# A change to a kernel

A Trainium2 kernel in raw Bass. Each change is traced through the code before it is run; then its result is given, and at the end why.

## The inputs

From the reference program:

~~~python
D_MODEL = 1024
BATCH = 1
SEQ = 256
DEPTH = 2
HEAD_DIM = 64
A_HEADS = D_MODEL // 256
A_VDIM = 2 * HEAD_DIM
A_QK_WIDTH = A_HEADS * 2 * HEAD_DIM
A_V_WIDTH = A_HEADS * A_VDIM
B_HEADS = D_MODEL // 128
B_WIDTH = B_HEADS * HEAD_DIM
IN_WIDTH = 2 * A_QK_WIDTH + A_V_WIDTH + 3 * B_WIDTH
MIX_WIDTH = A_V_WIDTH + B_WIDTH
D_FF = 2816
GRID_W = 64
NA_ROWS = 8
NA_COLS = 16
POOL_WINDOWS = (2, 4, 8, 16)
POOL_GROUPS = 4
POOL_GROUP_DIM = D_MODEL // POOL_GROUPS
ROPE_THETA = 10000.0
Q_BLOCK = 128
EPS = 1e-6
N_MOD = 9
N_EVEN = (DEPTH + 1) // 2
N_ODD = DEPTH // 2
NEG_INF = -1e30
kernel_name = "hybrid_diffattn_natten_pool_macaron_adaln"
_drawn_inputs = setup_inputs
def setup_inputs(seed: int = 0) -> dict:
    key = jax.random.key(seed)
    ks = jax.random.split(key, 17)
    def nrm(k, shape, s):
        return jax.random.normal(k, shape, jnp.float32) * s
    return {
        "x": nrm(ks[0], (BATCH, SEQ, D_MODEL), 1.0),
        "c": nrm(ks[1], (BATCH, D_MODEL), 1.0),
        "ada_w": nrm(ks[2], (DEPTH, D_MODEL, N_MOD * D_MODEL), 0.02),
        "ada_b": nrm(ks[3], (DEPTH, N_MOD * D_MODEL), 0.02),
        "norm_g": 1.0 + nrm(ks[4], (DEPTH, 3, D_MODEL), 0.02),
        "ff_w13": nrm(ks[5], (DEPTH, 2, D_MODEL, 2 * D_FF), D_MODEL ** -0.5),
        "ff_w2": nrm(ks[6], (DEPTH, 2, D_FF, D_MODEL), D_FF ** -0.5),
        "w_in": nrm(ks[7], (N_EVEN, D_MODEL, IN_WIDTH), D_MODEL ** -0.5),
        "w_out": nrm(ks[8], (N_EVEN, MIX_WIDTH, D_MODEL), MIX_WIDTH ** -0.5),
        "a_qk_norm": 1.0 + nrm(ks[9], (N_EVEN, 2, HEAD_DIM), 0.02),
        "a_lambda": nrm(ks[10], (N_EVEN, 4, HEAD_DIM), 0.1),
        "a_subln": 1.0 + nrm(ks[11], (N_EVEN, A_VDIM), 0.02),
        "b_qk_norm": 1.0 + nrm(ks[12], (N_EVEN, 2, HEAD_DIM), 0.02),
        "b_rpb": nrm(ks[13], (N_EVEN, B_HEADS, 2 * NA_ROWS - 1, 2 * NA_COLS - 1), 0.1),
        "pool_w": nrm(ks[14], (N_ODD, POOL_GROUPS, POOL_GROUP_DIM, POOL_GROUP_DIM), POOL_GROUP_DIM ** -0.5),
        "pool_b": nrm(ks[15], (N_ODD, D_MODEL), 0.02),
        "pool_scale": 1.0 + nrm(ks[16], (N_ODD, D_MODEL), 0.1),
    }
def setup_inputs(seed=0):
    import zlib
    import numpy as np
    out = dict(_drawn_inputs(seed))
    spreads = {}
    factors = {'norm_g': 5.25,
     'a_qk_norm': 8.0,
     'a_lambda': 4.857,
     'a_subln': 35.273,
     'b_qk_norm': 8.0,
     'b_rpb': 25.105,
     'pool_b': 54.131,
     'pool_scale': 3.188}
    for name, (base, spread) in spreads.items():
        noise = np.random.default_rng([zlib.crc32(name.encode()), seed]).standard_normal(out[name].shape)
        drawn = base * np.exp(spread * noise) if base else spread * noise
        out[name] = __import__('jax').numpy.asarray(drawn.astype(out[name].dtype))
    for name, factor in factors.items():
        out[name] = (out[name] * factor).astype(out[name].dtype)
    return out
~~~

## The kernel

This version passes the check below. Parts that the changes do not touch are left out, as marked.

~~~python
import math
from contextlib import ExitStack
import numpy as np
import concourse.bass as bass
from concourse import mybir
P = 128
D = 1024
SEQ = 256
TT = SEQ // P
KT = D // P
DFF = 2816
NC = DFF // P
NMOD = 9
HD = 64
A_HEADS = 4
B_HEADS = 8
GRID_W = 64
ROWS = SEQ // GRID_W
NA_ROWS, NA_COLS = 8, 16
EPS = 1e-6
NEG = -1e30
LAM0 = 0.8 - 0.6 * math.exp(0.0)
SCALE = HD ** -0.5
WINDOWS = (2, 4, 8, 16)
F32 = mybir.dt.float32
F32R = mybir.dt.float32r
ACT = mybir.ActivationFunctionType
ALU = mybir.AluOpType
AX = mybir.AxisListType
FFN_PAIR = [0, 19, 30, 42]
WIN_PAIR, WOUT_PAIR, POOL_PAIR = 11, 17, 41
ADA_RING = 4
SUB_OF_FFN = [0, 2, 3, 5]
MIX_Y_BANK = (4, 2)
PAIRS = NC // 2
LAST = PAIRS - 1
VECTORS = (0, 1, 2, 3, 4, 6, 7, 5, 8, 9, 10, 15, 16, 11, 13, 12, 14, 17)
ADA_FIRST = [2, 8, 13, 17]
ADA_COUNT = [{3: 5, 4: 5, 5: 6, 6: 6, 7: 6, 8: 6, 9: 6}, {p: 5 for p in range(2, 10)},
             {p: 4 for p in range(2, 10)}, {2: 4, 3: 4}]
ACC_IN_XN = (1, 3, 5, 9, 11, 13, 15)
# ... lines 42 to 49 stand in the diff
HLO = [0, 16, 40, 56, 72, 80]
HLO_MIX = 32
HHI = {0: 0, 1: 16, 2: 32, 3: 48, 5: 64}
HALVED = [(s, t) for s in range(1, 7) for t in range(TT)]
RS_AT = [0, 2, 9, 11, 13, 15]
POOL_BANK = [6, 7, 4, 5]
WIN_COLS = [0, 1, 3, 4, 2, 5]
WIN_SEGS = ("qa", "ka", "qb", "kb", "va", "vb")
PIECES = 2 * (FFN_PAIR[3] + PAIRS)
OWN_SLOTS, SLOTS = 4, 7
MIX_PIECES = range(2 * WIN_PAIR, 2 * FFN_PAIR[1])
POOL_PIECES = range(2 * POOL_PAIR, 2 * POOL_PAIR + 2)
RING_PIECES = range(2 * FFN_PAIR[3], 2 * FFN_PAIR[3] + 2)
BIAS_OVER = 2 * WOUT_PAIR - 1
ARENA_BUSY = [range(0), range(18, 2 * FFN_PAIR[1]), range(76, 2 * FFN_PAIR[3])]
def plan_slots():
    slot, before, last = [], [], [-1] * SLOTS
    for n in range(PIECES):
        if n in RING_PIECES:
            slot.append(SLOTS + n - RING_PIECES[0])
            before.append(POOL_PIECES[0] - 2)
            continue
        if n < 2 * FIRST:
            slot.append(n)
            before.append(-1)
            last[n] = n
            continue
        for busy in ARENA_BUSY:
            if n in busy:
                end = [busy[-1]] * (SLOTS - OWN_SLOTS)
                if busy[0] == ARENA_BUSY[1][0]:
                    end[0] = end[1] = BIAS_OVER
                last[OWN_SLOTS:] = [max(v, end[i] + i / 10) for i, v in enumerate(last[OWN_SLOTS:])]
        own = any(n in busy for busy in ARENA_BUSY)
        i = min(range(OWN_SLOTS if own else SLOTS), key=lambda i: last[i])
# ... lines 85 to 110 left out
def first_pair(g):
    return next((f, p) for f in range(4) for p in range(PAIRS) if (g, 0) in ada_in_pair(f, p))
# ... lines 113 to 122 left out
def summed_tiles(q):
    return [j for j in range(KT) if j not in PE_TILES[q]]
def tiles_summed(q):
    return sum(len(summed_tiles(i)) for i in range(q))
# ... lines 127 to 130 left out
def u_done_count(f, p):
    return (PAIRS + 1) * f + p
# ... lines 133 to 138 left out
def pair_bank(f, p):
    return 0 if (f, p) == (0, 2) else 4 + 2 * ((PAIRS * f + p) % 2)
def turn_bank(f, p):
    return 4 + 2 * ((PAIRS * f + p) % 2)
def spare_bank(f, p):
    return 4 + 2 * ((PAIRS * f + p + 1) % 2)
# ... lines 145 to 160 left out
def build_program(nc, x_in, c_col, ada_w, ada_bT, norm_gT, ff_w13, ff_w2, w_in, w_out, a_qk_norm,
# ... lines 162 to 164 left out
    with ctx:
# ... lines 166 to 169 left out
        def sb_with_alias(name, shape, alias, alias_shape, skip=0):
            at = (nc.sbuf_base + 31) // 32 * 32
            return sb(name, shape), nc.alloc_sbuf_tensor_at(alias, alias_shape, F32R, offset=at + 4 * skip)
# ... lines 173 to 203 left out
        modc = sb("modc", [P, 2 * NMOD, KT])
# ... lines 205 to 207 left out
        acol = sb("acol", [P, 6, KT])
# ... lines 209 to 244 left out
        x_mod = xn[:, :, :].rearrange("p t n -> p (t n)").rearrange("p (j n) -> p j n", j=KT)
# ... lines 246 to 249 left out
        def turned_pair(q, kk):
            return x_turned[:, 2 * q + kk, :]
# ... lines 252 to 265 left out
        raw2_in = [sem(f"raw2_in{i}") for i in range(4)]
        w13_t0, rope_in, uT_done = sem("w13_t0"), sem("rope_in"), sem("uT_done")
        first_in = [sem(f"first_in{i}") for i in range(2 * QUARTERS)]
        unit_in = [sem(f"unit_in{i}") for i in range(FIRST * QUARTERS)]
        unit_hi, unit_lo, x_copied = sem("unit_hi"), sem("unit_lo"), sem("x_copied")
# ... lines 271 to 277 left out
        first_used, first_acol, first_mod = sem("first_used"), sem("first_acol"), sem("first_mod")
        ada_used, mod_ps, mod_red, mod_done = sem("ada_used"), sem("mod_ps"), sem("mod_red"), sem("mod_done")
# ... lines 280 to 339 left out
        def _(sp):
# ... lines 341 to 353 left out
            def load_piece(n):
                if n in RING_PIECES:
                    sp.wait_ge(ada_used, ada_count(16, KT - 1))
                elif BEFORE[n] >= 0:
                    sp.wait_ge(unit_used, BEFORE[n] + 1)
                if n in (BIAS_OVER + 5, BIAS_OVER + 6):
                    sp.wait_ge(biased, B_HEADS)
                src = piece_src(n)
                raw = unit_src(n)[0]
                if len(src.shape) == 4:
                    dst = raw.rearrange("p (h k c) -> p h k c", h=2, k=4)
                else:
                    dst = raw.rearrange("p (k c) -> p k c", k=4)
                sp.dma_start(dst, src).then_inc(raw13_in[SLOT[n]], 16)
            loaded = [2 * FIRST]
            def load_until(n):
                while loaded[0] < PIECES and BEFORE[loaded[0]] <= n:
                    load_piece(loaded[0])
                    loaded[0] += 1
            def load_w2(f, q):
                n = NC * f + q
                if n >= 4:
                    sp.wait_ge(w2_used, n - 3)
                sp.dma_start(raw2[:, n % 4, :], w2_v[f][:, q, :]).then_inc(raw2_in[n % 4], 16)
            def load_bias(t, half, rk):
                rq = 2 * t + half
                off = (rk - rq + NA_ROWS - 1) * (2 * NA_COLS - 1) + NA_COLS - GRID_W
                src = bass.AP(tensor=b_rpb.tensor, offset=off,
                              ap=[[1, GRID_W], [(2 * NA_ROWS - 1) * (2 * NA_COLS - 1), B_HEADS], [1, GRID_W]])
                sp.dma_start(bias[half * 64:half * 64 + 64, t, :, rk, :], src).then_inc(bias_in, 16)
            def load_first(q):
                for a in range(2):
                    for v in range(2):
                        c0 = v * D + 256 * q
                        sp.dma_start(first_ada[q][:, 4 * a:4 * a + 4, v, :], ada_v[0][:, 4 * a:4 * a + 4, c0:c0 + 256]
                                     ).then_inc(first_in[2 * q + a], 16)
            def load_unit(q, i):
                n, c0 = FIRST * (q // 2) + i, 256 * FIRST_ORDER[i]
                sp.dma_start(unit_of(unit_src(n)[0], q), w13_v[0][:, :, 2 * q:2 * q + 2, c0:c0 + 256]
                             ).then_inc(unit_in[FIRST * q + i], 16)
            sp.dma_start(x[:, 0, :], x_v[:, 0, :]).then_inc(x_in_sem, 16)
            sp.dma_start(x[:, 1, :], x_v[:, 1, :]).then_inc(x_in_sem, 16)
            for q in range(2):
                load_first(q)
                for i in range(FIRST):
# ... lines 399 to 420 stand in the diff
                    if (f, p) == (0, 5):
                        sp.wait_ge(hlo_done, HLO[0] + 16)
                        sp.dma_start(rope[:, :, :, :], rope_cs).then_inc(rope_in, 16)
                        sp.dma_start(lamb[:, :, :].rearrange("p a b -> p (a b)"), row_bcast(a_lambda, 4 * HD)
                                     ).then_inc(rope_in, 16)
                        sp.dma_start(exch[:, :], exchange).then_inc(small_in, 16)
                        sp.dma_start(gnorm[:, :, :].rearrange("p a b -> p (a b)"), row_bcast(a_qk_norm, 2 * HD)
                                     ).then_inc(small_in, 16)
                        sp.dma_start(bnorm[:, :], b_qk_normT).then_inc(small_in, 16)
                        sp.dma_start(subln[:, :], bass.AP(tensor=a_subln.tensor, offset=a_subln.offset,
                                                          ap=[[1, P], [1, 1]])).then_inc(small_in, 16)
# ... lines 432 to 438 stand in the diff
                        load_w2(f + 1, 0)
                        load_w2(f + 1, 1)
                    if f == 0 and p >= PAIRS - 2:
                        sp.wait_ge(unit_used, last_in((4, 5), MIX_PIECES[0]) + 1)
                        for i in range(2 * ROWS):
                            load_bias(p - PAIRS + 2, i // ROWS, i % ROWS)
                if f == 0:
                    for n in MIX_PIECES:
                        load_until(n)
                if f == 2:
                    for n in POOL_PIECES:
                        load_until(n)
            sp.wait_ge(x_done, 2 * 5 + 1)
            sp.dma_start(out_v[:, 0, :], x[:, 0, :]).then_inc(out_sem, 16)
            sp.wait_ge(x_half, x_half_count(6, 1))
            sp.dma_start(out_v[:, 1, 0:512], x[:, 1, 0:512]).then_inc(out_sem, 16)
            sp.wait_ge(x_done, 2 * 5 + 2)
            sp.dma_start(out_v[:, 1, 512:D], x[:, 1, 512:D]).then_inc(out_sem, 16)
            sp.wait_ge(out_sem, 48)
        @block.gpsimd
        def _(pool):
            def ada_vector(g, first=0, last=KT):
                layer, v = divmod(VECTORS[g], NMOD)
                for j in range(first, last):
                    n = KT * g + j
                    if n >= 2 * KT + ADA_RING:
                        pool.wait_ge(ada_used, ada_count(*divmod(n - ADA_RING, KT)))
                    elif n == 2 * KT:
                        pool.wait_ge(first_used, tiles_summed(QUARTERS))
                        pool.wait_ge(mod_ps, QUARTERS)
                    pool.dma_start(ada[:, j % ADA_RING, :], ada_v[layer][:, j, v * D:(v + 1) * D]
                                   ).then_inc(ada_in[j % ADA_RING], 16)
            nc.gpsimd.memset(neg_half[:, :], -0.5).then_inc(half_set, 1)
            def rms(width, wait_sem, wait_at, cols, tmp_at, plus, to):
                pool.wait_ge(wait_sem, wait_at)
                if width == 1:
                    nc.gpsimd.tensor_scalar(rstd[:, to], ss[:, cols], plus, EPS, ALU.add, ALU.add
                                            ).then_inc(rstd_tmp, 1)
                else:
                    nc.gpsimd.tensor_scalar(rstd[:, to], ss[:, cols], 1.0 / width, EPS, ALU.mult, ALU.add
                                            ).then_inc(rstd_tmp, 1)
                pool.wait_ge(rstd_tmp, tmp_at)
# ... lines 481 to 523 left out
            nc.gpsimd.tensor_tensor(e_sq2, e0, e0, ALU.mult).then_inc(esq_done, 1)
            pool.wait_ge(esq_done, 1)
            nc.gpsimd.tensor_scalar(e_sq[:, 1, :], e_sq[:, 0, :], EPS, 0.0, ALU.mult, ALU.add).then_inc(esq_done, 1)
# ... lines 527 to 529 left out
            nc.gpsimd.tensor_tensor(rstd[:, 0:8], ss[:, 0:8], e_sq[:, 1, :], ALU.add).then_inc(rstd_tmp, 1)
# ... lines 531 to 542 left out
            for n, src in enumerate((pool_b, pool_scale)):
# ... lines 544 to 554 left out
        def _(act):
# ... lines 556 to 575 left out
            def norm_out(s, t, first=0, last=KT):
                g = NMOD * (s // 3) + 3 * (s % 3)
                act.wait_ge(acol_done, s)
                for j in range(first, last):
                    if j % 4 == 0:
                        act.wait_ge(xT_done, 4 * (s - (s == 5)) + 2 * t + j // 4 + 1)
                    nc.scalar.activation(h32[:, t, j, :], ps[:, norm_bank(s, t) + j // 4, (j % 4) * P:(j % 4) * P + P],
                                         ACT.Identity, bias=modc[:, g, j:j + 1], scale=acol[:, s, j:j + 1]
# ... lines 584 to 608 left out
            def gate_start(g):
# ... lines 610 to 612 left out
                else:
                    act.wait_ge(mod_ps, columns_summed(before))
# ... lines 615 to 627 left out
            def u_high(f, p):
                act.wait_ge(uT_done, u_done_count(f, p + 1))
                pair = PAIRS * f + p
# ... lines 631 to 633 left out
            def w2_high(Q):
                act.wait_ge(raw2_in[Q % 4], 16 * (Q // 4 + 1))
# ... lines 636 to 643 left out
            def u_high_tile(f, t):
                act.wait_ge(uT_done, u_done_count(f, LAST + t + 1))
                act.wait_ge(w2_used, NC * f + NC - 4)
                u_hi = u_split(PAIRS * f + LAST)[0].rearrange("p (q n) -> p q n", q=2)[:, :, t * P:(t + 1) * P]
                nc.scalar.activation(u_hi, ps[:, pair_bank(f, LAST) + t, 0:256].rearrange("p (q n) -> p q n", q=2),
                                     ACT.Copy).then_inc(uhi_done, 1)
            def ffn(f):
                Q0, n0 = NC * f, 2 * FFN_PAIR[f]
# ... lines 652 to 681 left out
                if f < 3:
                    split_hi(n0 + 2 * PAIRS)
                w2_high(Q0 + NC - 3)
# ... lines 685 to 687 left out
                w2_high(Q0 + NC - 2)
                silu_tile(f, 0)
                w2_high(Q0 + NC - 1)
                u_high_tile(f, 0)
                if f < 3:
                    split_hi(n0 + 2 * PAIRS + 1)
# ... lines 694 to 696 left out
                    split_hi(RING_PIECES[0])
                silu_tile(f, 1)
                if f < 2:
                    norm_out(s, 0, 0, 4)
                u_high_tile(f, 1)
                if f < 2:
                    norm_out(s, 0, 4, 8)
                if f == 2:
                    split_hi(RING_PIECES[1])
                if f < 3:
                    norm_squares(s, 1, 0)
                    norm_squares(s, 1, 1)
                if f == 2:
                    for half in range(2):
                        gate_copy(4, half, half)
            act.dma_start(cond[:, :], c_col).then_inc(cond_done, 16)
            act.dma_start(ident[:, :], identity).then_inc(ident_in, 16)
            act.dma_start(adab[:, :, :], ada_bT).then_inc(adab_in, 16)
            act.dma_start(ngT[:, :, :], norm_gT).then_inc(adab_in, 16)
            act.wait_ge(cond_done, 16)
            nc.scalar.activation(cond[:, :], cond[:, :], ACT.Silu).then_inc(cond_done, 1)
            act.wait_ge(adab_in, 32)
            act.wait_ge(ident_in, 16)
            def unit_high(q, i):
                n, u = FIRST * (q // 2) + i, FIRST * q + i
                act.wait_ge(unit_in[u], 16)
                if n >= 4:
                    act.wait_ge(unit_used, n - 3)
                src, (hi, _) = unit_src(n)
                nc.scalar.activation(unit_rows(hi, q), unit_rows(src, q), ACT.Copy).then_inc(unit_hi, 1)
            def first_high(q):
                act.wait_ge(first_acol, q + 1)
                act.wait_ge(x_copied, q + 1)
                for kk in range(2):
# ... lines 731 to 737 stand in the diff
            norm_squares(0, 0)
            norm_squares(0, 1)
            for q in range(QUARTERS):
                act.wait_ge(xT_done, q + 1)
                nc.scalar.activation(x_turned[:, 2 * q:2 * q + 2, :].rearrange("p j n -> p (j n)"),
                                     ps[:, TURN_BANK[q], :], ACT.Copy).then_inc(x_copied, 1)
            for q in range(QUARTERS):
                unit_high(q, 0)
                unit_high(q, 1)
                if q:
                    unit_high(q, 2)
                first_high(q)
                if q == 0:
                    unit_high(q, 2)
            silu(0, 0)
            w2_high(0)
            w2_high(1)
            silu(0, 2)
            u_high(0, 0)
            silu(0, 1)
            w2_high(2)
            u_high(0, 1)
            split_hi(2 * FIRST)
            w2_high(3)
            split_hi(2 * FIRST + 1)
            gate_start(2)
            w2_high(4)
            ffn(0)
            split_hi(2 * WIN_PAIR + 2)
            norm_out(1, 1)
            def win_evac(w, tiles=range(TT)):
                seg = WIN_SEGS[w]
                for t in tiles:
                    if seg[0] == "v":
# ... lines 772 to 923 left out
        def _(dve):
# ... lines 925 to 937 left out
            def u_mul(f, p):
# ... lines 939 to 944 left out
                V.tensor_tensor(u_of(f, p)[:, :, :], s_of(f, p)[:, :, :], ps[:, z:z + 2, 256:512], ALU.mult
                                ).then_inc(u_done, 1)
            def u_low(f, p):
                dve.wait_ge(uhi_done, u_done_count(f, p + 1))
                u_hi, u_lo = u_split(PAIRS * f + p)
                V.tensor_tensor(u_lo[:, :], ps[:, turn_bank(f, p), :], u_hi[:, :].bitcast(F32), ALU.subtract
                                ).then_inc(ulo_done, 1)
            def u_mul_tile(f, t):
                dve.wait_ge(silu_done, u_done_count(f, LAST + t + 1))
                dve.wait_ge(uT_done, u_done_count(f, LAST))
                V.tensor_tensor(u_buf[:, t, :], s_buf[:, t, :], ps[:, pair_bank(f, LAST) + t, 256:512], ALU.mult
                                ).then_inc(u_done, 1)
            def u_low_tile(f, t):
                dve.wait_ge(uhi_done, u_done_count(f, LAST + t + 1))
                u_hi, u_lo = (v.rearrange("p (q n) -> p q n", q=2)[:, :, t * P:(t + 1) * P]
                              for v in u_split(PAIRS * f + LAST))
                V.tensor_tensor(u_lo, ps[:, pair_bank(f, LAST) + t, 0:256].rearrange("p (q n) -> p q n", q=2),
                                u_hi.bitcast(F32), ALU.subtract).then_inc(ulo_done, 1)
            def ada_tile(g, j):
                w = ada_weights(dve, g, j)
                dst = acc_of(g)
                if j == 0:
                    if g >= 2 and not is_row(g):
                        before = acc_before(g)
                        if is_gate(before):
                            dve.wait_ge(gate_ps, 2 * gate_of(before) + 2)
                        else:
                            dve.wait_ge(mod_ps, columns_summed(before))
                    if g in (3, 9):
                        dve.wait_ge(xT_done, {3: 4, 9: 12}[g])
                    if is_row(g):
                        if g == POOL_SHIFT:
                            dve.wait_ge(row_bias, KT)
                        else:
                            dve.wait_ge(gate_bias, KT * (gate_of(g) + 1))
                        V.scalar_tensor_tensor(dst, w, cond[:, 0:1], dst, ALU.mult, ALU.add).then_inc(ada_used, 1)
                    else:
                        V.tensor_scalar(dst, w, cond[:, 0:1], None, ALU.mult).then_inc(ada_used, 1)
                else:
                    dve.wait_ge(ada_used, ada_count(g, j) - 1)
                    V.scalar_tensor_tensor(dst, w, cond[:, j:j + 1], dst, ALU.mult, ALU.add
                                           ).then_inc(ada_used, 1)
            def first_tile(q, j):
                w = first_weights(dve, q, j).rearrange("p v n -> p (v n)")
                dst = acc[:, q % 2 * 512:q % 2 * 512 + 512]
                at = summed_tiles(q).index(j)
                if at == 0:
                    if q >= 2:
                        dve.wait_ge(mod_ps, q - 1)
                    V.tensor_scalar(dst, w, cond[:, j:j + 1], None, ALU.mult).then_inc(first_used, 1)
                else:
                    dve.wait_ge(first_used, tiles_summed(q) + at)
                    V.scalar_tensor_tensor(dst, w, cond[:, j:j + 1], dst, ALU.mult, ALU.add).then_inc(first_used, 1)
            def first_columns(q):
                c = slice(2 * q, 2 * q + 2)
                dve.wait_ge(mod_ps, q + 1)
                V.tensor_tensor(modc[:, 0:2, c], ps[:, SUM_BANK, 4 * q:4 * q + 4].rearrange("p (v k) -> p v k", v=2),
                                adab[:, 0:2, c], ALU.add).then_inc(mod_red, 1)
                dve.wait_ge(mod_red, q + 1)
# ... lines 1004 to 1009 stand in the diff
                V.tensor_tensor(hT_lo[:, both, :], x_mod[:, both, :], hT_hi[:, both, :].bitcast(F32), ALU.subtract
                                ).then_inc(hlo_done, 4)
            def unit_low(q, i):
                n = FIRST * (q // 2) + i
                dve.wait_ge(unit_hi, FIRST * q + i + 1)
                src, (hi, lo) = unit_src(n)
                V.tensor_tensor(unit_rows(lo, q), unit_rows(src, q), unit_rows(hi, q).bitcast(F32), ALU.subtract
                                ).then_inc(unit_lo, 1)
            def sum_low(g):
                dve.wait_ge(sum_hi, splits_before(g) + 1)
                V.tensor_tensor(acc_low(g), acc_of(g), xn_r[:, 1, :].bitcast(F32), ALU.subtract).then_inc(sum_lo, 1)
            def mod_half(g, half, bank):
                n, v = columns_before(g), VECTORS[g]
                dve.wait_ge(mod_ps, 2 * n + half + 1)
                V.tensor_reduce(mraw[:, 0, 4 * half:4 * half + 4], ps[:, bank, :].rearrange("p (k n) -> p k n", n=P),
                                AX.X, ALU.add).then_inc(mod_red, 1)
                if half:
                    dve.wait_ge(mod_red, 2 * n + 2)
                    V.tensor_tensor(modc[:, v:v + 1, :], mraw[:, 0:1, :], adab[:, v:v + 1, :], ALU.add
                                    ).then_inc(mod_done, 1)
            def mod_out(g):
                for half in range(2):
                    mod_half(g, half, MOD_BANK + half)
            def make_acol(s):
                g = NMOD * (s // 3) + 3 * (s % 3)
                dve.wait_ge(mod_done, ACOL_AT[s])
                V.scalar_tensor_tensor(acol[:, s, :], modc[:, g + 1, :], 1.0, ngT[:, s, :], ALU.add, ALU.mult
                                       ).then_inc(acol_done, 1)
            def residual(s, t, sem_, at, part=None):
                dve.wait_ge(gate_ready, 2 * s)
                dve.wait_ge(sem_, at)
                yb = MIX_Y_BANK[t] if s == 2 else 2 * t
                c, b0, b1 = slice(0, D), yb, yb + 2
                if part is not None:
                    c, b0, b1 = slice(part * D // 2, (part + 1) * D // 2), yb + part, yb + part + 1
                g = pool_gate if s == 5 else gate[:, :]
                V.tensor_tensor(xn[:, t, c], ps[:, b0:b1, :].rearrange("p b n -> p (b n)"), g[:, c], ALU.mult
# ... lines 1047 to 1049 left out
                V.tensor_tensor(x[:, t, c], x[:, t, c], xn[:, t, c], ALU.add
                                ).then_inc(x_half if part == 0 else x_done, 1)
            xt_n = [0]
            def norm_scale(s, t):
                dve.wait_ge(rstd_done, RS_AT[s] + t + 1)
                V.tensor_scalar(xn[:, t, :], x[:, t, :], rstd[:, t:t + 1], None, ALU.mult).then_inc(xn_done, 1)
            def pool_scaled(t, part=None):
# ... lines 1057 to 1062 left out
                V.tensor_tensor(xn[:, t, c], x[:, t, c], scale_row[:, c], ALU.mult).then_inc(h_tmp, 1)
            def pool_shifted(t, part=None):
# ... lines 1065 to 1067 left out
                V.scalar_tensor_tensor(xn[:, t, c], xn[:, t, c], rstd[:, t:t + 1], shift_row[:, c], ALU.mult, ALU.add
                                       ).then_inc(h_half if part == 0 else xn_done, 1)
            def pool_scale_bias():
                dve.wait_ge(pool_in, 32)
                dve.wait_ge(ada_used, ada_count(16, KT - 1))
                V.tensor_tensor(acc_of(16), acc_of(16), v_sb[:, 1, :], ALU.mult).then_inc(pool_step, 1)
# ... lines 1074 to 1092 left out
            def ffn(f):
                Q0, n0 = NC * f, 2 * FFN_PAIR[f]
                for p in range(0 if f else FIRST, LAST):
# ... lines 1096 to 1118 left out
                    if g == POOL_SCALE:
                        make_acol(4)
                        dve.wait_ge(acol_done, 4)
                        V.tensor_copy(scale_hi[:, :], acol[:, 4, :]).then_inc(scale_split, 1)
                        dve.wait_ge(scale_split, 1)
                        V.tensor_tensor(scale_lo[:, :], acol[:, 4, :], scale_hi[:, :].bitcast(F32), ALU.subtract
# ... lines 1125 to 1132 left out
                s, nxt, g = SUB_OF_FFN[f] + 1, n0 + 2 * PAIRS, sum_in_pair(f, LAST)
# ... lines 1134 to 1136 left out
                w2_low(Q0 + NC - 3)
# ... lines 1138 to 1144 left out
                w2_low(Q0 + NC - 2)
                u_mul_tile(f, 0)
                w2_low(Q0 + NC - 1)
# ... lines 1148 to 1173 left out
                residual(s, 1, w2_used, NC * (f + 1), part=1)
                if f == 2:
                    for part in range(2):
                        pool_scaled(1, part)
                    for part in range(2):
                        pool_shifted(1, part)
                    split_lo(RING_PIECES[1], 0)
                elif f < 3:
                    norm_scale(s, 1)
                if f < 2:
                    norm_split(s, 1)
            def mixer_setup():
                dve.wait_ge(rope_in, 32)
                dve.wait_ge(small_in, 16 * 4)
                V.tensor_scalar(bnorm[:, 0:1], bnorm[:, 0:1], SCALE, None, ALU.mult).then_inc(bnorm_done, 1)
                V.tensor_scalar(gnorm[:, 0, :], gnorm[:, 0, :], SCALE, None, ALU.mult).then_inc(setup_step, 1)
                dve.wait_ge(setup_step, 1)
                for cs in range(2):
                    for t in range(TT):
                        V.tensor_tensor(rope_g[:, cs, t, :, :].rearrange("p q (h d) -> p (q h) d", d=32),
                                        gnorm[:, :, :].rearrange("p q (h d) -> p (q h) d", d=32),
                                        rope[:, cs, t, :].unsqueeze(1).to_broadcast([P, 4, 32]), ALU.mult
                                        ).then_inc(setup_step, 1)
                V.tensor_scalar(subln[:, 0:1], subln[:, 0:1], 1.0 - LAM0, None, ALU.mult).then_inc(setup_step, 1)
                V.tensor_tensor(lamb[:, 0:4:2, :], lamb[:, 0:4:2, :], lamb[:, 1:4:2, :], ALU.mult).then_inc(setup_step, 1)
                dve.wait_ge(setup_step, 7)
                V.tensor_reduce(lam[:, 0:2], lamb[:, 0:4:2, :], AX.X, ALU.add).then_inc(lam_done, 1)
            V.memset(ones[:, :], 1.0).then_inc(setup_done, 1)
            dve.wait_ge(setup_done, 1)
            V.tensor_copy(ones_r[:, :], ones[:, :]).then_inc(setup_done, 1)
            dve.wait_ge(cond_done, 17)
            dve.wait_ge(adab_in, 32)
            for at, j in enumerate(summed_tiles(0)):
                if at == len(summed_tiles(0)) // 2:
                    norm_scale(0, 0)
                    norm_scale(0, 1)
# ... lines 1210 to 1224 stand in the diff
            w2_low(1)
            u_mul(0, 2)
            u_low(0, 0)
            u_mul(0, 1)
            w2_low(2)
            u_low(0, 1)
            split_lo(2 * FIRST)
            w2_low(3)
            split_lo(2 * FIRST + 1)
            w2_low(4)
            ffn(0)
            def qk_sums(n):
                dve.wait_ge(sq_done, n + 1)
                V.tensor_reduce(ss[:, 16 * (n % 2):16 * (n % 2) + 16], gate[:, :].rearrange("p (g d) -> p g d", d=HD),
                                AX.X, ALU.add).then_inc(qred_done, 1)
            def qk_scale(n):
                if n == 1:
                    dve.wait_ge(qk_step, 6)
                dve.wait_ge(rstd_done, RS_AT[1] + 2 + n + 1)
                rs = rstd[:, 16 * (n % 2):16 * (n % 2) + 16].rearrange("p (t h) -> p t h", t=TT)
                qk = qk_of(n).rearrange("p t (h d) -> p t h d", d=HD)
                V.tensor_tensor(qk, qk, rs.unsqueeze(3).to_broadcast([P, TT, 8, HD]), ALU.mult
                                ).then_inc(qk_done, 1 if n >= 2 else 2)
            def qk_tables(n, cs):
                dve.wait_ge(win_out, 2 * n + 2)
                V.tensor_tensor(mix[:, cs, :].rearrange("p (t h d) -> p t h d", t=TT, d=HD),
                                qk_of(n).rearrange("p t (h d) -> p t h d", d=HD),
                                rope_g[:, cs, :, n, :].unsqueeze(2).to_broadcast([P, TT, 8, HD]), ALU.mult
                                ).then_inc(qk_step, 1)
            def qk_rotate(n):
                dve.wait_ge(qk_step, 2 * n + 2)
                dve.wait_ge(sq_done, n + 1)
                qk = qk_of(n).rearrange("p t (h d) -> p t h d", d=HD)
                xc, xs = (mix[:, cs, :].rearrange("p (t h d) -> p t h d", t=TT, d=HD) for cs in range(2))
                rotated = qk_step if n else qk_done
                V.tensor_tensor(qk[:, :, :, 0:32], xc[:, :, :, 0:32], xs[:, :, :, 32:64], ALU.subtract
                                ).then_inc(rotated, 1)
                V.tensor_tensor(qk[:, :, :, 32:64], xs[:, :, :, 0:32], xc[:, :, :, 32:64], ALU.add
                                ).then_inc(rotated, 1)
            def row_max(h):
# ... lines 1265 to 1271 left out
                V.tensor_tensor(nmx[:, both, :], nmx[:, both, :], q_rstd[:, both, :], ALU.mult).then_inc(nmx_done, 2)
            def biased_max(u):
# ... lines 1274 to 1277 left out
                V.tensor_tensor(e_slot(u), ps[:, score_bank(u), :].rearrange("p (t n) -> p t n", t=TT),
                                bias[:, :, v, :, :].rearrange("p t r c -> p t (r c)"), ALU.add).then_inc(biased, 1)
# ... lines 1280 to 1287 left out
            def combine(h):
# ... lines 1289 to 1291 left out
                V.scalar_tensor_tensor(erec[:, 2 * h, :], esum[:, 2 * h, :], lam[:, 0:1], erec[:, 2 * h + 1, :],
                                       ALU.mult, ALU.mult).then_inc(erec_done, 1)
                dve.wait_ge(erec_done, 2 * h + 2)
                a, b = (2 * h) % 4, (2 * h + 1) % 4
                for t in range(TT):
                    V.scalar_tensor_tensor(e_buf[:, a, t, :], e_buf[:, b, t, :], erec[:, 2 * h, t:t + 1],
                                           e_buf[:, a, t, :], ALU.mult, ALU.add).then_inc(comb_done, 1)
            def lambdas():
# ... lines 1300 to 1302 left out
                V.tensor_scalar(lam[:, 0:1], lam[:, 0:1], -LAM0, None, ALU.add).then_inc(lam_done, 1)
                dve.wait_ge(lam_done, 4)
            def a_scale():
                dve.wait_ge(rstd_done, RS_AT[1] + 2 + 4 + 1)
                for m in range(2):
                    rs = rstd[:, 0:2 * A_HEADS].rearrange("p (t h) -> p t h", t=TT)[:, :, 2 * m:2 * m + 2]
                    V.tensor_tensor(mix[:, :, m * 256:m * 256 + 256].rearrange("p t (h d) -> p t h d", d=P), a_out(m),
                                    rs.unsqueeze(3).to_broadcast([P, TT, 2, P]), ALU.mult).then_inc(omul_done, 1)
            def a_low(m):
                dve.wait_ge(mixa_hi, m + 1)
                hi, lo = (v[:, 2 * m:2 * m + 2, :].rearrange("p j n -> p (j n)") for v in (hT_hi, hT_lo))
                V.scalar_tensor_tensor(lo, ps[:, 6 + m, :], subln[:, 0:1], hi.bitcast(F32), ALU.mult, ALU.subtract
                                       ).then_inc(hlo_done, 2)
            def b_scale(m):
# ... lines 1317 to 1321 left out
                V.tensor_tensor(mix[:, :, 512 + m * 256:768 + m * 256].rearrange("p t (h d) -> p t h d", d=HD), b_out(m),
                                erec[:, u:u + 4, :].rearrange("p h t -> p t h").unsqueeze(3
                                                                                          ).to_broadcast([P, TT, 4, HD]),
                                ALU.mult).then_inc(mixb, 1)
# ... lines 1326 to 1419 left out
        def _(pe):
# ... lines 1421 to 1429 left out
            def three(out, pairs, first, last, shared=False):
                for m, (a, b) in enumerate(pairs):
# ... lines 1432 to 1443 left out
            def first_rows(q, rows):
                for j in rows:
                    w = first_weights(pe, q, j)
                    for v in range(2):
                        for k in range(2):
                            c0 = 4 * q + 2 * v + k
                            mm(ps[:, SUM_BANK, c0:c0 + 1], w[:, v, k * P:(k + 1) * P], cond[:, j:j + 1],
                               start=(j, v, k) == (PE_TILES[q][0], 0, 0), stop=False, skip_group_check=True)
            def first_sum(q):
                pe.wait_ge(first_used, tiles_summed(q + 1))
# ... lines 1454 to 1458 left out
                ins.then_inc(mod_ps, 1)
# ... lines 1460 to 1462 left out
                for _ in range(n):
                    mm(ps[:, 1, :], ones_r[:, :], rows, start=True, stop=True)
            def unit_split(q, i):
                return (unit_of(v, q) for v in unit_src(FIRST * (q // 2) + i)[1])
            def unit_out(i, t):
                return ps[:, pair_bank(0, FIRST_ORDER[i]) + t, :].rearrange("p (m c) -> p m c", m=2)
            def unit_high_part(q, i):
                pe.wait_ge(unit_hi, FIRST * q + i + 1)
                if (q, i) == (0, 1):
                    pe.wait_ge(x_copied, QUARTERS)
                wh, _ = unit_split(q, i)
                for kk in range(2):
                    k = 2 * q + kk
                    if i == 0:
                        pe.wait_ge(hhi_done, 4 * q + 2 * kk + 2)
                    for t in range(TT):
                        mm(unit_out(i, t), hT_hi[:, k, t * P:(t + 1) * P], wh[:, :, kk, :], start=k == 0, stop=False)
            def unit_low_part(q, i):
                pe.wait_ge(hlo_done, 4 * q + 4)
                wh, _ = unit_split(q, i)
                for kk in range(2):
                    k = 2 * q + kk
                    for t in range(TT):
                        mm(unit_out(i, t), hT_lo[:, k, t * P:(t + 1) * P], wh[:, :, kk, :], start=False, stop=False)
            def unit_second(q, i):
                pe.wait_ge(unit_lo, FIRST * q + i + 1)
                _, wl = unit_split(q, i)
                for t in range(TT):
                    for kk in range(2):
                        k = 2 * q + kk
                        ins = mm(unit_out(i, t), hT_hi[:, k, t * P:(t + 1) * P], wl[:, :, kk, :], start=False,
                                 stop=k == KT - 1)
                if q % 2:
                    ins.then_inc(unit_used, 1)
# ... lines 1497 to 1504 stand in the diff
                    for i in range(FIRST):
                        unit_high_part(q, i)
                    for i in range(FIRST):
                        unit_low_part(q, i)
                    unit_second(q, 0)
                    pe.wait_ge(mod_red, q + 1)
                    first_rows(q + 1, PE_TILES[q + 1])
                    unit_second(q, 1)
                    first_sum(q + 1)
                    unit_second(q, 2)
                for i in range(FIRST):
                    unit_high_part(QUARTERS - 1, i)
                for i in range(FIRST):
                    unit_low_part(QUARTERS - 1, i)
                    if i == FIRST - 1:
                        u_transpose(0, 0)
                    unit_second(QUARTERS - 1, i)
            def w13_ahead(f):
                n = piece_of(f, 1, 0)
                pe.wait_ge(hi13_done, split_count(n))
                wh = unit_src(n)[1][0].rearrange("p (m k c) -> p m k c", m=2, k=4)
                out = ps[:, pair_bank(f, 1), :].rearrange("p (m c) -> p m c", m=2)
                for k in range(4):
                    mm(out, hT_hi[:, k, 0:P], wh[:, :, k, :], start=k == 0, stop=False)
                    mm(out, hT_lo[:, k, 0:P], wh[:, :, k, :], start=False, stop=False)
            def w13_behind(f):
                n = piece_of(f, 1, 0)
                pe.wait_ge(lo13_done, split_count(n))
                wl = unit_src(n)[1][1].rearrange("p (m k c) -> p m k c", m=2, k=4)
                out = ps[:, pair_bank(f, 1), :].rearrange("p (m c) -> p m c", m=2)
                for k in range(4):
                    mm(out, hT_hi[:, k, 0:P], wl[:, :, k, :], start=False, stop=False)
                w13(f, 1, 0, [1])
            def w13(f, p, half, tiles=range(TT), between=None, at=1):
# ... lines 1539 to 1541 left out
                for t in tiles:
                    tok = slice(t * P, (t + 1) * P)
                    for kk in range(4):
                        k = 4 * half + kk
# ... lines 1546 to 1549 left out
                        three(out, ((hh, wh[:, :, kk, :]), (hh, wl[:, :, kk, :])), k == 0, False)
                        if p == 0:
                            pe.wait_ge(hlo_done, HLO[SUB_OF_FFN[f]] + 8 * t + k + 1)
                        ins = three(out, ((hl, wh[:, :, kk, :]),), False, k == KT - 1)
                        if kk == at and between is not None:
# ... lines 1555 to 1567 left out
            def w2_halves(f, t, half_done, done):
                Q0 = NC * f + NC - 2
# ... lines 1570 to 1585 left out
            def w2(Q, tiles=range(TT), last=False, done=w2_used):
                first = Q % NC == 0
                f, p = Q // NC, Q % NC // 2
# ... lines 1589 to 1604 left out
            def mod_half(g, half, bank):
# ... lines 1606 to 1610 left out
                ins.then_inc(mod_ps, 1)
# ... lines 1612 to 1649 left out
            def ffn(f):
                Q0, s_in, s_out = NC * f, SUB_OF_FFN[f], SUB_OF_FFN[f] + 1
                if f:
                    w13(f, 0, 0, [0])
                    w13(f, 0, 1, [0], between=lambda: norm_transpose(s_in, 1), at=2)
# ... lines 1655 to 1693 left out
                w2(Q0 + NC - 4, tiles=[0], done=None)
                u_transpose(f, LAST, [0])
                w2(Q0 + NC - 3, tiles=[0], done=None)
# ... lines 1697 to 1703 left out
                w2(Q0 + NC - 4, tiles=[1])
                u_transpose(f, LAST, [1])
                w2(Q0 + NC - 3, tiles=[1])
# ... lines 1707 to 1722 left out
            keep_clock(SPINS[0])
# ... lines 1724 to 1726 left out
            def proj(n, out_of, tiles=range(TT), hs=None, hi_wait=None, start=False, stop=False, done=True, t0_done=None, between=None):
                pe.wait_ge(lo13_done, split_count(n))
                for t, kk in [(t, kk) for t in tiles for kk in range(4)]:
                    k = 4 * (n % 2) + kk
                    if hi_wait is not None:
                        hi_wait(t, k)
                    if start and kk == 0 and n % 2 == 0 and n >= 2 * WIN_PAIR + 2 and n < 2 * WOUT_PAIR:
# ... lines 1734 to 1736 left out
                    wh, wl = (v[:, kk * 512:kk * 512 + 512] for v in unit_src(n)[1])
                    three(out_of(t), ((hh, wh), (hh, wl)), start and kk == 0, False)
                    if hs is not None:
                        pe.wait_ge(hlo_done, hs + 8 * t + k + 1)
                    ins = three(out_of(t), ((hl, wh),), False, stop and kk == 3)
                    if t0_done is not None and kk == 3:
                        ins.then_inc(t0_done, 1)
                        t0_done = None
                    if between is not None and kk == 1:
# ... lines 1746 to 1936 left out
            for t in range(TT):
                for g in range(4):
# ... lines 1939 to 1941 left out
                    for kk in range(2):
                        k = 2 * g + kk
# ... lines 1944 to 1948 left out
                        ins = three(dst, ((hh, wh), (hh, wl), (hl, wh)), t == 1 and k % 4 == 0, t == 0 and kk == 1,
# ... lines 1950 to 1990 left out
~~~

## The check

Each version is built for the chip and then run in the instruction-level simulator with its race detector on. The run must end, and the outputs must be finite and agree with the reference within bounds. A version can fail by a data race, a semaphore race, a deadlock, NaN or inf, wrong values, a read of memory that it has not written, or a refusal by the build. The simulator fills memory that was never written with NaN and refuses most reads of bytes that still belong to an earlier tile. The race detector takes semaphore waits and drains, with what follows from them, as order. Queue order serves between TensorE's matmuls and transposes, except in the row-tile case below; on another engine it does not order a compute instruction's write after an earlier compute instruction's read, whatever the distance. It also counts as data races, when nothing orders them, two engines on one PSUM bank and 32-partition quadrant, reads included; two matmuls from different row tiles of one tiling mode into one bank and quadrant; and two Pool instructions in which different Q7 cores both read or both write the same 16 partitions, the cores being counted from each operand's start partition. A wait on an engine's compute instruction covers its earlier compute instructions. Most reads of SBUF or PSUM bytes last written under another tensor's name are refused, padding included.

## Change 1, to the kernel above

~~~diff
--- before.py
+++ after.py
@@ -42,8 +42,8 @@
 MOD_BANK = 6
 FIRST, QUARTERS = 3, 4
 FIRST_ORDER = (0, 2, 1)
-PE_TILES = ((1, 3, 5, 7), (7,), (7,), (7,))
-SPINS = (26, 4, 4)
+PE_TILES = ((1, 3, 7), (7,), (7,), (7,))
+SPINS = (30, 2, 5)
 TURN_BANK, SUM_BANK = (2, 6, 7, 0), 3
 POOL_SHIFT, POOL_SCALE = 15, 14
 ACOL_AT = (0, 2, 4, 6, 9, 8)
@@ -399,22 +399,15 @@
                     load_unit(q, i)
             load_first(2)
             load_unit(2, 0)
-            sp.wait_ge(first_used, tiles_summed(1))
-            sp.wait_ge(mod_ps, 1)
-            load_first(3)
             sp.wait_ge(first_used, tiles_summed(2))
             sp.wait_ge(mod_ps, 2)
             load_unit(2, 1)
             load_unit(2, 2)
+            load_first(3)
             for i in range(FIRST):
                 load_unit(3, i)
             for q in range(4):
                 load_w2(0, q)
-            load_piece(6)
-            load_piece(7)
-            load_w2(0, 4)
-            load_w2(0, 5)
-            loaded[0] = 8
             for f in range(4):
                 for p in range(PAIRS):
                     load_until(2 * (FFN_PAIR[f] + p) + 1)
@@ -432,7 +425,7 @@
                     if (f, p) == (1, 0):
                         sp.wait_ge(tp_fill, tp_head(3))
                     if 2 * p + 2 < NC:
-                        if f or p > 1:
+                        if f or p:
                             load_w2(f, 2 * p + 2)
                             load_w2(f, 2 * p + 3)
                     elif f < 3:
@@ -731,7 +724,7 @@
                     j = 2 * q + kk
                     nc.scalar.activation(hT_hi[:, j, :], turned_pair(q, kk), ACT.Identity, bias=modc[:, 0, j:j + 1],
                                          scale=acol[:, 0, j:j + 1]).then_inc(hhi_done, 2)
-                for kk in range(2):
+                for kk in range(2 if q else 0):
                     j = 2 * q + kk
                     nc.scalar.activation(x_mod[:, j, :], turned_pair(q, kk), ACT.Identity, bias=modc[:, 0, j:j + 1],
                                          scale=acol[:, 0, j:j + 1]).then_inc(first_mod, 1)
@@ -1004,6 +997,11 @@
                 V.scalar_tensor_tensor(acol[:, 0, c], modc[:, 1, c], 1.0, ngT[:, 0, c], ALU.add, ALU.mult
                                        ).then_inc(first_acol, 1)
             def first_low(q):
+                if q == 0:
+                    dve.wait_ge(x_copied, QUARTERS)
+                    for kk in range(2):
+                        V.tensor_scalar(x_mod[:, kk, :], turned_pair(q, kk), acol[:, 0, kk:kk + 1],
+                                        modc[:, 0, kk:kk + 1], ALU.mult, ALU.add).then_inc(first_mod, 1)
                 dve.wait_ge(first_mod, 2 * q + 2)
                 dve.wait_ge(hhi_done, 4 * q + 4)
                 both = slice(2 * q, 2 * q + 2)
@@ -1210,15 +1208,15 @@
                 first_tile(0, j)
             for q in range(QUARTERS):
                 first_columns(q)
+                if q == 0:
+                    first_low(q)
                 unit_low(q, 0)
-                first_low(q)
+                unit_low(q, 1)
+                if q:
+                    first_low(q)
                 if q < QUARTERS - 1:
-                    for at, j in enumerate(summed_tiles(q + 1)):
+                    for j in summed_tiles(q + 1):
                         first_tile(q + 1, j)
-                        if at == 0:
-                            unit_low(q, 1)
-                else:
-                    unit_low(q, 1)
                 unit_low(q, 2)
             w2_low(0)
             u_mul(0, 0)
@@ -1497,8 +1495,8 @@
             def first_pairs():
                 first_rows(0, PE_TILES[0][:2])
                 first_turn()
+                first_rows(0, PE_TILES[0][2:])
                 keep_clock(SPINS[1])
-                first_rows(0, PE_TILES[0][2:])
                 first_sum(0)
                 keep_clock(SPINS[2])
                 for q in range(QUARTERS - 1):
~~~

### Trace

1. Hunks in order.
 a. `PE_TILES[0]` drops tile 5 and `SPINS` becomes (30, 2, 5). Touched: `summed_tiles(0)`, all `tiles_summed` counts, `first_used`, PSUM bank 3 (sums) and bank 1 (spins).
 b. SP: `load_first(3)` moves behind `load_unit(2, 1)` and `load_unit(2, 2)`, its own two waits go, and the hand-made `load_piece(6)`, `load_piece(7)`, `load_w2(0, 4)`, `load_w2(0, 5)`, `loaded[0] = 8` go. Touched: `first_ada[3]`, raw slots, `raw2`.
 c. SP: `if f or p > 1` becomes `if f or p`. Touched: `raw2` slots 0 and 1.
 d. ACT `first_high`: for q = 0 the two `x_mod` activations go. Touched: `x_mod`, `first_mod`.
 e. DVE `first_low`: for q = 0 two `tensor_scalar` make `x_mod[:, 0]` and `x_mod[:, 1]` from `x_turned`, `acol`, `modc`.
 f. DVE main loop: `first_low(0)` goes directly behind `first_columns(0)`; `unit_low(q, 1)` goes ahead of the first tiles.
 g. PE: row 7 of quarter 0 goes ahead of `keep_clock(SPINS[1])`.

2. Hunk a, counts. `summed_tiles(0)` was [0, 2, 4, 6] and is [0, 2, 4, 5, 6]; the others stay [0..6]. So `tiles_summed(1)` = 5, `tiles_summed(2)` = 12, and `tiles_summed(QUARTERS)` = 26. DVE issues exactly 5 + 7 + 7 + 7 = 26 `first_used` increments. In `first_tile(0, 5)`, `at` is 3 and the wait is `first_used >= 3`, given by tiles 0, 2, 4. The norm scales sit at `at == 5 // 2 = 2`, which is j = 4, the same tile as before (4 // 2 = 2 of [0, 2, 4, 6]). PE rows 1, 3 and then 7, with DVE's 0, 2, 4, 5, 6, cover all eight tiles once. The start flag is on `(1, 0, 0)`, issued first. The counts close.

3. Hunk b, `load_first(3)`. It waited for `first_used >= tiles_summed(1)` and `mod_ps >= 1`. It now stands behind `sp.wait_ge(first_used, tiles_summed(2))` and `sp.wait_ge(mod_ps, 2)`, which are larger values of the same counters, so any reuse of quarter 0's bytes stays protected. Could SP block itself? `mod_ps` 2 comes from `first_sum(1)`, which needs quarter 1's ada data and units (0, i), (1, i), all started in `for q in range(2)`. No cycle.

4. Hunk b, pieces. `loaded` starts at `2 * FIRST` = 6, so pieces 6 and 7 are now taken by `load_until(1)` at pair (0, 0). `plan_slots` gives pieces 0 to 5 slots 0 to 5; the never-used slot 6 has `last` = -1, so piece 6 gets it if the left-out tail records the old `last` as BEFORE. Piece 7 then follows piece 0, and piece 8 follows piece 1. Their waits are `unit_used >= 1` and `>= 2`, both met in q = 1 of the PE loop, where `unit_second` increments without needing these loads. The units they await, (2, i) and (3, i), are already queued.

5. Hunk c. For (0, 0), `2 * p + 2` = 2, already loaded by `for q in range(4)`. For (0, 1) the pair 4, 5 is now loaded once, with `w2_used >= 1` and `>= 2`; (0, 2) loads 6, 7. Nothing is skipped or doubled. Before those, `load_until(3)` may wait for `unit_used` up to 4, produced by the PE at `unit_second(3, 0)`, ahead of any need for w2 chunk 4. This closes.

6. Hunks d and e, `first_mod`. q = 0 takes two DVE increments, q = 1 two ACT ones. Could ACT's increments meet DVE's wait for 2? ACT's `first_high(1)` waits `first_acol >= 2`, issued by `first_columns(1)`, which follows DVE's own `wait_ge(first_mod, 2)`. No, they cannot. The values 2, 4, 6, 8 still match `2 * q + 2`.

7. Hunk e, the write to `x_mod`. This is a view of `xn`; chunks 0 and 1 are `xn[:, 0, 0:512]`, which PE's transposes read. `dve.wait_ge(x_copied, QUARTERS)` needs all four ACT copies, each behind `act.wait_ge(xT_done, q + 1)`, so the transposes are over. The same wait orders the read of `x_turned` behind its writer. This closes.

8. Hunk e, the scalar operands. `modc[:, 0, kk:kk + 1]` is written by `first_columns(0)` with `mod_red` and followed by `dve.wait_ge(mod_red, q + 1)`, so it is ordered. `acol[:, 0, kk:kk + 1]` is written by the next DVE instruction, `V.scalar_tensor_tensor(acol[:, 0, c], ...).then_inc(first_acol, 1)`, the last of `first_columns(0)`. What waits for it on DVE? The next line in the stream is `first_low(0)`: its first wait is `x_copied >= 4`, then the `tensor_scalar` reading `acol`. There is no wait for `first_acol`.

9. Could `x_copied` imply it? The four copies wait only on `xT_done`, and stand ahead of `first_high(0)`, the place where ACT waits on `first_acol`. So no. Could `mod_red` imply it? Its increment is on the instruction before the `acol` write. Could queue order serve? The Trainium skill's VectorE page says the drain does not make a same-engine read-after-write safe without a semaphore, and its measured case is a `[P, 1]` statistic used as the next instruction's per-partition scalar, read stale. Here the reader at kk = 0 is the very next engine instruction; the intervening wait belongs to the sequencer. The code elsewhere places a wait for this pattern, as in `make_acol(4)` then `dve.wait_ge(acol_done, 4)`. The bytes `acol[:, 0, 0:1]` are written and read with nothing ordering them, on every schedule.

10. Hunk f, remaining order. `first_low(0)` waits `hhi_done >= 4` from ACT's `first_high(0)`, which needs `first_acol` 1 and `x_copied` 1 and does not wait for DVE's `unit_low`. `unit_low(q, 1)` waits `unit_hi >= 3q + 2`, which ACT gives before `first_high(q)`. For q = 2, `unit_high(2, 1)` needs `unit_used >= 1`, from `unit_second(1, 0)`, whose `unit_lo` 4 is behind DVE already. `unit_high(2, 2)` needs `unit_used >= 2` from `unit_second(1, 1)`, also past. No deadlock.

11. Hunk g. Row 7 writes bank 3 and the spins write bank 1, both from TensorE in issue order. Bank 1 is later restarted by unit (0, 1) with `start=k == 0`. This closes.

12. Weighing. Counts, loads and the mixed `first_mod` increments hold, and no deadlock shows. The one fault is the missing order between the write of `acol[:, 0, 0:2]` and the two reads behind it on the Vector queue. It is certain on every schedule and is met early, in quarter 0. The forecast is a data race report.

Verdict before the run: it fails with a data race (chance of passing: 6 in 100).

### Result

The version failed with a data race.

~~~text
RaceCondition: Single-core race (core 0)
READ(acol) without proper synchronization with prior op WRITE(acol) which is DVE instruction #11, but this READ is only synchronized with DVE instructions through #10.
Prior Instruction I-2097 : DVE TensorScalarPtr wait:S[mod_red]>=1 out=[dt.float32@acol_set:[[48, 128], [1, 2]]] in=[dt.float32@modc_set+8:[[144, 128], [1, 2]], 1, dt.float32@ngT_set:[[48, 128], [1, 2]]] op0=AluOpType.add reverse0=False op1=AluOpType.mult reverse1=False apply_transpose=False is_tensor_scalar_addr=False is_scalar_tensor_tensor=True is_tensor_tensor_scan=False negate_second_output=False  update:S[first_acol]++1
Current Instruction I-2099 : DVE TensorScalarPtr wait:S[x_copied]>=4 out=[dt.float32@xn_set:[[2048, 128], [1, 256]]] in=[dt.float32@arena_set+4096:[[12288, 128], [1, 256]], dt.float32@acol_set:[[48, 128], [1, 1]], dt.float32@modc_set:[[144, 128], [1, 1]]] op0=AluOpType.mult reverse0=False op1=AluOpType.add reverse1=False apply_transpose=False is_tensor_scalar_addr=False is_scalar_tensor_tensor=False is_tensor_tensor_scan=False negate_second_output=False  update:S[first_mod]++1
~~~

## Trying a fix

Steps 8 and 9 found this fault. Instruction #11, I-2097, is the `acol` write in `first_columns(0)` that increments `first_acol`; I-2099 is the `kk` = 0 `tensor_scalar` of `first_low`, behind `x_copied` >= 4 only and synchronized through #10. The repair supplies a DVE wait for `first_acol` >= 1.

~~~diff
--- before.py
+++ after.py
@@ -999,4 +999,5 @@
             def first_low(q):
                 if q == 0:
+                    dve.wait_ge(first_acol, 1)
                     dve.wait_ge(x_copied, QUARTERS)
                     for kk in range(2):
~~~

The new wait is on the increment of the `acol` write itself, so both `tensor_scalar` reads come after it; `modc` is already covered by `mod_red`. The write stands earlier on DVE and needs nothing from this wait, so no deadlock is added and no count changes. What remains is a second fault hidden by the first, in the moved loads, where lines left out decide the slots. That risk looks moderate. Chance of passing: 77 in 100.

The patched version passed the check.

The run confirms that the `acol` reads are now ordered and that the new SP load order, the split `first_mod` increments and the moved row 7 raise no fault in the simulator; the patched version was not run on a chip. The wait for `first_acol` cures the race and orders no more than the two reads need. It keeps every line of the change. None of its hunks was tested alone.

## Why change 1 failed

The deciding rule starts from the VectorE page of the Trainium skill: a same-engine read-after-write is not made safe by the DRAIN; for the check the reader then needs a wait that covers its writer, or an explicit drain. Before the change ACT made these `x_mod` chunks, behind `act.wait_ge(first_acol, q + 1)`. A chip could be harmed when `x_copied` is already 4 as DVE arrives; if DVE stalls on that wait, the write may land first.

The trace in hindsight. Steps 8 and 9 decided it. Recounted: 5, 12 and 26 for `tiles_summed`, `first_tile(0, 5)` waiting for 3, and `unit_lo` 4 agree with the code. One detail of step 3 is false: `first_sum(1)` stands in the q = 0 pass of the PE loop, so it needs the units (0, i) but not (1, i); its conclusion, no cycle, is unaffected. One detail of step 4 is false as well: the waits for `unit_used >= 1` and `>= 2` await `unit_second(1, 0)` and `unit_second(1, 1)`, as that step says just before, and not the units (2, i) and (3, i); the units (1, i) are queued too, so its conclusion holds. Step 4 rests on the left-out end of `plan_slots`, and says so with "if"; step 3 rests on where `first_ada` lies, which is left out too. The first failure alone tests none of the later load steps. The patched version keeps the load order, the split `first_mod` increments and the moved row, and it passed, so in the simulator those doubts close too.

To carry over. To carry over: when a change moves work onto the Vector engine that produces its operands, check each operand made there, per-partition scalars included, for a wait that covers the instruction that wrote it, directly or through other engines, or for an explicit drain; the wait that the former engine made does not move along.
